# A change to a kernel

A Trainium2 kernel in raw Bass. Each change is traced through the code before it is run; then its result is given, and at the end why.

## The inputs

From the reference program:

~~~python
D_MODEL = 1024
BATCH = 1
SEQ = 256
DEPTH = 2
GRID_W = 64
CTX_LEN = 256
EPS = 1e-6
F_FLOOR = 1e-20
N_MOD = 6
HG_WIDTH = 512
HG_HEADS = 4
HG_DIM = HG_WIDTH // HG_HEADS
CHUNK = 16
SC_WIDTH = 512
SC_HALF = SC_WIDTH // 2
CONV_W = 3
IN_COLS = 5 * HG_WIDTH + 3 * SC_WIDTH
SPLITS = tuple(HG_WIDTH * i for i in range(1, 6)) + (5 * HG_WIDTH + SC_WIDTH, 5 * HG_WIDTH + 2 * SC_WIDTH)
PEER_HEADS = 8
PEER_QDIM = 256
PEER_HALF = PEER_QDIM // 2
N_KEYS = 128
N_EXPERTS = N_KEYS * N_KEYS
PEER_TOPK = 16
PEER_BLOCK = 128
N_MIXERS = 3
N_LAYERS_A = (DEPTH + 2) // N_MIXERS
N_LAYERS_B = (DEPTH + 1) // N_MIXERS
N_LAYERS_C = DEPTH // N_MIXERS
HEAD_DIM = 64
N_HEADS = D_MODEL // (2 * HEAD_DIM)
V_HEAD_DIM = 2 * HEAD_DIM
Q_BLOCK = 128
ROPE_THETA = 10000.0
D_FF = 4 * D_MODEL
HYENA_EMB_DIM = 33
HYENA_FILTER_ORDER = 64
HYENA_SHORT_WIDTH = 3
HYENA_DECAY_TARGET = 1e-2
HYENA_FAST_DECAY_PCT = 0.3
HYENA_SLOW_DECAY_PCT = 1.5
CONV_WIDTH = 31
NORM_EPS = 1e-6
LN_EPS = 1e-5
def setup_inputs(seed=0):
    out = dict(first_inputs(seed))
    for name, value in second_inputs(seed + 1).items():
        if name != "x":
            out[name + "_2"] = value
    return out
def setup_inputs(seed=0):
    import zlib
    import numpy as np
    out = dict(_drawn_inputs(seed))
    spreads = {}
    factors = {'ctx': 15.378,
     'c_ctx': 6.63,
     'norm_mlp_post_2': 2.872,
     'attn_lambda_2': 8.0,
     'attn_subln_2': 21.499,
     'hy_b_in_2': 4.31,
     'hy_b_short_2': 5.367,
     'hy_filt_freq_2': 3.697,
     'hy_b_out_2': 64.0,
     'norm_mix_pre_2': 2.779,
     'norm_mix_post_2': 2.839}
    for name, (base, spread) in spreads.items():
        noise = np.random.default_rng([zlib.crc32(name.encode()), seed]).standard_normal(out[name].shape)
        drawn = base * np.exp(spread * noise) if base else spread * noise
        out[name] = jnp.asarray(drawn.astype(out[name].dtype))
    for name, factor in factors.items():
        out[name] = (out[name] * factor).astype(out[name].dtype)
    return out
~~~

## The kernel

This version passes the check below. Parts that the changes do not touch are left out, as marked.

~~~python
from contextlib import ExitStack
import itertools
import numpy as np
import concourse.bass as bass
from concourse import mybir
from concourse.alu_op_type import AluOpType as ALU
ACT = mybir.ActivationFunctionType
AX = mybir.AxisListType.X
F32 = mybir.dt.float32
F32R = mybir.dt.float32r
U32 = mybir.dt.uint32
U8 = mybir.dt.uint8
P = 128
T = 256
NT = T // P
D = 1024
KT = D // P
# ... lines 18 to 43 left out
class Linear:
    def __init__(self, src, n, g0, e0, gens, split, m0, count):
        self.src, self.n, self.g0, self.e0, self.gens = src, n, g0, e0, gens
        self.split, self.m0 = split, m0
        self.count = count
def program(nc, A, out):
# ... lines 50 to 58 left out
    with ctx:
        ring = sb("ring", [P, 2, KT, CW])
# ... lines 61 to 63 left out
        hT = sb("hT", [P, KT, T])
# ... lines 65 to 83 left out
        hT_hi, hT_lo = rounded("hT_hi", [P, KT, T], "hT"), rounded("hT_lo", [P, KT, T], "hB")
# ... lines 85 to 113 left out
        ring_done = sem("ring_done")
# ... lines 115 to 210 left out
        def linear(src, n, gens=None, split=False):
            m0, count = sum(counts[True]), []
            for c in range(n):
                slot = (place[0] + c) % 2
                counts[split][slot] += 1
                count.append(counts[split][slot])
            L = Linear(src, n, place[0], place[1], gens or n, split, m0, count)
# ... lines 218 to 231 left out
        def plan_in(m, l, order, split=False):
            w = chunked(A["w_in"][l])
            L_in[m] = linear(lambda c: w(order[c]), len(order), split=split)
        def plan_out(m, l):
            L_out[m] = linear(chunked(A["w_out"][l]), 2)
        def plan_wq(p, l, split=False):
            L_wq[p] = linear(chunked(A["peer_wq"][l]), 4, split=split)
# ... lines 239 to 253 left out
        L_qkv = linear(chunked(A["attn_w_qkv"]), 6, split=True)
        L_ao = linear(chunked(A["attn_w_out"]), 2)
        L_up, L_down = {}, {}
        L_up[0] = linear(chunked(A["w_mlp_in"][0]), 8, split=True)
        L_down[0] = linear(chunked_deep(A["w_mlp_out"][0]), 8, 2, split=True)
        L_hin = linear(chunked(A["hy_w_in"]), 6, split=True)
        L_hout = linear(chunked(A["hy_w_out"]), 2)
        L_up[1] = linear(chunked(A["w_mlp_in"][1]), 8, split=True)
        L_down[1] = linear(chunked_deep(A["w_mlp_out"][1]), 8, 2, split=True)
        STAGES = [(L_ao, "o_0", "n_m0", L_up[0]), (L_down[0], "m_0", "n_h", L_hin),
# ... lines 264 to 372 left out
        mixT = hT
# ... lines 374 to 511 left out
        def _(sp):
            def chunk(L, c, i, u):
                g = L.g0 + u
                sp.wait_ge(ring_done, i * 2 + (g + 1))
                if L.split:
# ... lines 517 to 529 left out
            def load_rows(name):
                if name in ALT_ROWS:
                    if name == "p_c0":
                        sp.wait_ge(ring_done, L_in[0].g0 + L_in[0].n + 2)
# ... lines 534 to 596 left out
            load_rows("n_x1")
            weights(L_in[3])
            load_rows("n_c1")
            weights(L_in[2])
            load_rows("r_x1")
            sp.dma_start(cs[:, :, :], A["ctx_2"].rearrange("(t p) d -> p t d", p=P)).then_inc(ctx2_in, 16)
            weights(L_out[3])
            peer_weights("p_x1", 2)
            modulation(3)
            modulated(3)
            load_rows("n_kv")
            weights(L_kv)
            load_rows("final")
            load_rows("n_q")
            weights(L_qkv)
            load_rows("o_0")
            weights(L_ao)
            load_rows("n_m0")
            weights(L_up[0])
            load_rows("m_0")
            load_rows("n_h")
            weights(L_down[0])
            weights(L_hin)
            load_rows("o_1")
            weights(L_hout)
            load_rows("n_m1")
            weights(L_up[1])
            load_rows("m_1")
            weights(L_down[1])
        @block.tensor
        def _(pe):
            pe.sem_inc(ring_done, 2)
            def enter(L, u, i=0, e=None):
                g = L.g0 + u
                if L.split:
                    pe.wait_ge(low_done, i * (2 * QUARTERS) + QUARTERS * (L.m0 + u + 1))
                else:
                    pe.wait_ge(ring_full[g % 2], i * 16 + 16 * L.count[u])
                if e is not None:
                    pe.wait_ge(bank_free, i * 2 + (e + 1))
                return g % 2
            def tokens_chunk(s, e, lhs, k0=0, first=True, last=True):
                for t in range(NT):
                    for k in range(KT):
                        mm = pe.matmul(ps[:, 2 * (e % 2) + t, :], lhs[:, k0 + k, t * P:(t + 1) * P],
                                       ring[:, s, k, :], start=first and k == 0, stop=last and k == KT - 1)
                mm.then_inc(ring_done, 1)
            def features_chunk(s, e, rhs):
                for b in range(4):
                    o = ps[:, 2 * (e % 2) + b // 2, (b % 2) * T:(b % 2 + 1) * T]
                    for k in range(KT):
                        mm = pe.matmul(o, ring[:, s, k, b * P:(b + 1) * P], rhs[:, k, :],
                                       start=k == 0, stop=k == KT - 1)
                mm.then_inc(ring_done, 1)
            def split_products(out_, stationary, moving, first, last):
                pe.matmul(out_, stationary[0], moving[0], start=first, stop=False)
                pe.matmul(out_, stationary[0], moving[1], start=False, stop=False)
                return pe.matmul(out_, stationary[1], moving[0], start=False, stop=last)
            def split_tokens_chunk(s, e, lhs, k0, first, last):
                for t in range(NT):
                    for k in range(KT):
                        ts = slice(t * P, (t + 1) * P)
                        mm = split_products(ps[:, 2 * (e % 2) + t, :], [x[:, k0 + k, ts] for x in lhs],
                                            [w[:, s, k, :] for w in (w_hi, w_lo)], first and k == 0, last and k == KT - 1)
                mm.then_inc(ring_done, 1)
            def split_features_chunk(s, e):
                for b in range(4):
                    o = ps[:, 2 * (e % 2) + b // 2, (b % 2) * T:(b % 2 + 1) * T]
                    for k in range(KT):
                        mm = split_products(o, [w[:, s, k, b * P:(b + 1) * P] for w in (w_hi, w_lo)],
                                            [x[:, k, :] for x in (hT_hi, hT_lo)], k == 0, k == KT - 1)
                mm.then_inc(ring_done, 1)
            def features(L, rhs, c0=0):
                if L.n - c0 >= 4 and (L.n - c0) % 2 == 0:
                    with pe.Fori(0, (L.n - c0) // 2) as i:
                        for u in range(2):
                            s = enter(L, c0 + u, i, L.e0 + c0 + u)
                            if L.split:
                                split_features_chunk(s, L.e0 + u)
                            else:
                                features_chunk(s, L.e0 + c0 + u, rhs)
                else:
                    for c in range(c0, L.n):
                        features_chunk(enter(L, c, 0, L.e0 + c), L.e0 + c, rhs)
            def tokens(L, lhs):
                if L.n >= 4:
                    with pe.Fori(0, L.n // 2) as i:
                        for u in range(2):
                            s = enter(L, u, i, L.e0 + u)
                            if L.split:
                                split_tokens_chunk(s, L.e0 + u, (hT_hi, hT_lo), 0, True, True)
                            else:
                                tokens_chunk(s, L.e0 + u, lhs)
                else:
                    for c in range(L.n):
                        tokens_chunk(enter(L, c, 0, L.e0 + c), L.e0 + c, lhs)
            def turn_quarter(src, r, q, bank):
                t, half = q // 2, q % 2
                for j in range(4):
                    k = 4 * half + j
                    mm = pe.transpose(ps[:, bank, j * P:(j + 1) * P], src[:, t, k * P:(k + 1) * P], ident[:, :])
                mm.then_inc(tr_done, 1)
            def turn(name, src, ready, value):
                r = turn_no[name]
                for t in range(NT):
                    pe.wait_ge(ready, value(t))
                    if r:
                        pe.wait_ge(tr_out, 4 * r)
                    for half in range(2):
                        turn_quarter(src, r, 2 * t + half, 4 + 2 * t + half)
            def turned(name):
                pe.wait_ge(tr_out, 4 * (turn_no[name] + 1))
                if name in parts_of:
                    pe.wait_ge(tr_low, 4 * (low_no[name] + 1))
            def turn_norm(name):
                turn(name, norm_buf[name], normed, lambda t: NT * norm_no[name] + t + 1)
                turned(name)
            def turn_pieces(name, src, ready, value, slot):
                r = turn_no[name]
                for t in range(NT):
                    yield slot + t
                    pe.wait_ge(ready, value(t))
                    for half in range(2):
                        q = 2 * t + half
                        pe.wait_ge(tr_out, 4 * r + max(q - 1, 0))
                        turn_quarter(src, r, q, 4 + half)
                yield slot + NT
                turned(name)
            def turn_norm_pieces(name, slot):
                yield from turn_pieces(name, norm_buf[name], normed, lambda t: NT * norm_no[name] + t + 1, slot)
            def turn_tile(name, src, t):
                r = turn_no[name]
                pe.wait_ge(normed, NT * norm_no[name] + t + 1)
                pe.wait_ge(tr_out, 4 * r)
                for half in range(2):
                    turn_quarter(src, r, 2 * t + half, 4 + 2 * t + half)
            def tile_turned(name, t):
                pe.wait_ge(tr_out, 4 * turn_no[name] + 2 * t + 2)
            def modulation0(lo, hi):
                for L, c in L_mod0[lo:hi]:
                    s = enter(L, 0, 0, L.e0)
                    for k in range(KT):
                        mm = pe.matmul(ps[0:2, 2 * (L.e0 % 2), :], condS[:, k, 0:2], ring[:, s, k, :],
                                       start=k == 0, stop=k == KT - 1)
                    mm.then_inc(ring_done, 1)
            def modulation(l):
                L = L_mod[l]
                for c in range(L.n):
                    o = ps[0:2, 2 * ((L.e0 + c) % 2), :]
                    for half in range(2):
                        yield MOD_AT[l] + 2 * c + half
                        if half == 0:
                            s = enter(L, c, 0, L.e0 + c)
                        for k in range(4 * half, 4 * half + 4):
                            mm = pe.matmul(o, condS[:, k, 2 * (l // 2):2 * (l // 2) + 2], ring[:, s, k, :],
                                           start=k == 0, stop=k == KT - 1)
                    mm.then_inc(ring_done, 1)
            def out_of(h):
                return ps[:, 4 + h // 2, (h % 2) * T:(h % 2 + 1) * T]
            def attend(m, heads):
                for h in heads:
                    for st in range(NT):
                        mm = pe.matmul(out_of(h), ivN[:, st, h * P:(h + 1) * P], att[:, st, h, :], start=st == 0,
                                       stop=m == 0 and st == NT - 1)
                    if m != 0:
                        pe.matmul(out_of(h), states[:, 0, h, :], QF[:, h, :], start=False, stop=False)
                        mm = pe.matmul(out_of(h), states[:, 1, h, :], QB[:, h, :], start=False, stop=True)
# ... lines 764 to 793 left out
            def first_queries(p, t):
                L = L_wq[p]
                s = enter(L, 0) if t == 0 else L.g0 % 2
                for b in range(4):
                    o = ps[:, 2 * (L.e0 % 2) + t, b * P:(b + 1) * P]
                    for k in range(KT):
                        mm = pe.matmul(o, ring[:, s, k, b * P:(b + 1) * P], hT[:, k, t * P:(t + 1) * P],
                                       start=k == 0, stop=k == KT - 1)
                mm.then_inc(query_mm if t == 0 else ring_done, 1)
# ... lines 803 to 846 left out
            def mixer0():
                L = L_in[0]
                def part(c, lo, hi):
                    e = L.e0 + c
                    s = enter(L, c, 0, e) if lo == 0 else (L.g0 + c) % 2
# ... lines 852 to 863 left out
                    if hi == 4:
                        mm.then_inc(ring_done, 1)
# ... lines 866 to 882 left out
                for c in range(2):
                    enter(L, c, 0, L.e0 + c)
                    out_part(0, c, 0, CONV + SCAN, True, True).then_inc(tile_mm, 1)
                pe.wait_ge(mix_ready, 2)
                out_part(0, 0, 1, CONV + SCAN, True, True).then_inc(ring_done, 1)
                turn_tile("p_c0", hA, 0)
                out_part(0, 1, 1, CONV + SCAN, True, True).then_inc(ring_done, 1)
# ... lines 890 to 898 left out
            def front_pieces(m):
                L, times, n = L_in[m], TIMES[m], {1: 1, 3: 2}[m]
                for c in range(8):
                    e = L.e0 + c
                    for b in range(4):
                        yield times.chunk[c][b]
                        if b == 0:
                            s = enter(L, c, 0, e)
                        if c == 3:
                            t = b // 2
                            for k in range(4 * (b % 2), 4 * (b % 2) + 4):
                                mm = pe.matmul(ps[:, 2 * (e % 2) + t, :], hT[:, k, t * P:(t + 1) * P], ring[:, s, k, :],
                                               start=k == 0, stop=k == KT - 1)
                        else:
                            o = ps[:, 2 * (e % 2) + b // 2, (b % 2) * T:(b % 2 + 1) * T]
                            for k in range(KT):
                                mm = pe.matmul(o, ring[:, s, k, b * P:(b + 1) * P], hT[:, k, :],
                                               start=k == 0, stop=k == KT - 1)
                    mm.then_inc(ring_done, 1)
# ... lines 918 to 922 left out
            def out_pieces(L, slot):
                for c in range(2):
                    e = L.e0 + c
                    for b in range(4):
                        yield slot + 2 * c + b // 2
                        if b == 0:
                            s = enter(L, c, 0, e)
# ... lines 930 to 933 left out
                    mm.then_inc(ring_done, 1)
# ... lines 935 to 947 left out
            def query(p, c, b):
                L = L_wq[p]
                e = L.e0 + c
                s = enter(L, c, 0, e) if b == 0 else (L.g0 + c) % 2
                o = ps[:, 2 * (e % 2) + b // 2, (b % 2) * T:(b % 2 + 1) * T]
                for k in range(KT):
                    mm = pe.matmul(o, ring[:, s, k, b * P:(b + 1) * P], hT[:, k, :], start=k == 0, stop=k == KT - 1)
                if b == 3:
                    mm.then_inc(ring_done, 1)
# ... lines 957 to 991 left out
            def kv_pieces():
                L = L_kv
                for c in range(4):
                    e = L.e0 + c
                    for b in range(4):
                        yield KV + 5 + 4 * c + b
                        if b == 0:
                            s = enter(L, c, 0, e)
                        t = b // 2
                        for k in range(4 * (b % 2), 4 * (b % 2) + 4):
                            mm = pe.matmul(ps[:, 2 * (e % 2) + t, :], hT[:, k, t * P:(t + 1) * P], ring[:, s, k, :],
                                           start=k == 0, stop=k == KT - 1)
                    mm.then_inc(ring_done, 1)
                yield from turn_pieces("kc", kcN, bank_free, lambda t: L_kv.e0 + 2 + 2, KV + 23)
            def attention():
                for j in range(2):
                    scores(j)
                for j in range(NT * AH):
                    h, par = j // NT, j % 2
                    if j + 2 < NT * AH:
                        scores(j + 2)
                    pe.wait_ge(a_ready, j + 1)
                    for kt in range(4):
                        mm = pe.transpose(ps[:, par, kt * P:(kt + 1) * P], prob[:, par, 0, kt * P:(kt + 1) * P], ident[:, :])
                    mm.then_inc(a_turned, 1)
                    pe.wait_ge(a_out, j + 1)
                    if j >= 2:
                        pe.wait_ge(ao_norm, j - 1)
                    for kt in range(4):
                        mm = pe.matmul(ps[:, 2 + par, 0:P], aT[:, par, kt, :], vN[:, kt, h * P:(h + 1) * P],
                                       start=kt == 0, stop=kt == 3)
                    mm.then_inc(ao_mm, 1)
            def scores(j):
                h, t = j // NT, j % NT
                b = 4 + 2 * (j % 2)
                if j >= 2:
                    pe.wait_ge(s_exp, 2 * (j - 1))
                for half in range(2):
                    ds_ = slice(half * AD, (half + 1) * AD)
                    mm = pe.matmul(ps[:, b + half, :], qT[ds_, h, t * P:(t + 1) * P], kT[ds_, h, :], start=True, stop=True)
                mm.then_inc(s_mm, 1)
            def out_tokens(L):
                for t in range(NT):
                    for c in range(2):
                        s = (L.g0 + c) % 2
                        if t == 0:
                            enter(L, c)
                        if c == 0:
                            pe.wait_ge(bank_free, L.e0 + t + 1)
                        for k in range(KT):
                            mm = pe.matmul(ps[:, tile_banks(L, t) + c, :], hT[:, k, t * P:(t + 1) * P], ring[:, s, k, :],
                                           start=k == 0, stop=k == KT - 1)
                        if t == NT - 1:
                            mm.then_inc(ring_done, 1)
                    if t == 0:
                        mm.then_inc(y_mm, 1)
            def down_part(L, c, t):
                s, g = (L.g0 + c) % 2, c // 2
                ts = slice(t * P, (t + 1) * P)
                for k in range(KT):
                    mm = split_products(ps[:, tile_banks(L, t) + c % 2, :], [x[:, KT * g + k, ts] for x in (hid_hi, hid_lo)],
                                        [w[:, s, k, :] for w in (w_hi, w_lo)], g == 0 and k == 0, g == 3 and k == KT - 1)
                return mm
            def down(i):
                L = L_down[i]
                for c in range(6):
                    enter(L, c)
                    pe.wait_ge(hid, 8 * i + 2 * (c // 2) + 2)
                    for t in range(NT):
                        if c == 0:
                            pe.wait_ge(bank_free, L.e0 + t + 1)
                        mm = down_part(L, c, t)
                    mm.then_inc(ring_done, 1)
                enter(L, 6)
                pe.wait_ge(hid, 8 * i + 8)
                down_part(L, 6, 0)
                enter(L, 7)
                down_part(L, 7, 0).then_inc(y_mm, 1)
                down_part(L, 6, 1).then_inc(ring_done, 1)
                down_part(L, 7, 1).then_inc(ring_done, 1)
            def split_features_tile(s, e, t):
                ts = slice(t * P, (t + 1) * P)
                for b in range(4):
                    o = ps[:, 2 * (e % 2) + b // 2, (b % 2) * T + t * P:(b % 2) * T + (t + 1) * P]
                    for k in range(KT):
                        mm = split_products(o, [w[:, s, k, b * P:(b + 1) * P] for w in (w_hi, w_lo)],
                                            [x[:, k, ts] for x in (hT_hi, hT_lo)], k == 0, k == KT - 1)
                return mm
            def tile_split(name, t):
                tile_turned(name, t)
                pe.wait_ge(tr_low, 4 * low_no[name] + 2 * t + 2)
# ... lines 1083 to 1091 stand in the diff
                        pe.wait_ge(k_out, 2 * n + part)
                    for ft in range(NT):
                        for c in range(2):
                            for tt in range(NT):
                                mm = pe.matmul(ps[:, 4 + 2 * ft + c, :], basis[:, part, tt, ft * P:(ft + 1) * P],
                                               srcs[part](tt, c), start=tt == 0, stop=tt == NT - 1)
                    mm.then_inc(k_mm, 1)
            def filters():
                yield FILTERS + 1
                pe.wait_ge(filt_in, 16 * N_FILTER_TABS)
                for j in range(3):
                    if j:
                        yield FILTERS + 1 + 3 * j
                        pe.wait_ge(f_sin, j)
                    n_in = EMB if j == 0 else ORDER
                    pe.matmul(ps[0:ORDER, 0, 0:T], f_w[0:n_in, j, :], (f_emb if j == 0 else f_hid)[0:n_in, :],
                              start=True, stop=True).then_inc(f_mm, 1)
                for t in range(NT):
                    yield FILTERS + 10 + t
                    if t == 0:
                        pe.wait_ge(f_sin, 3)
                    else:
                        pe.wait_ge(f_taps, 1)
                    for c in range(4):
                        mm = pe.matmul(ps[:, c, :], f_hid[0:ORDER, t * P:(t + 1) * P], f_out[0:ORDER, c * 512:(c + 1) * 512],
                                       start=True, stop=True)
                    mm.then_inc(f_h, 1)
                for part in range(2):
                    for ft in range(NT):
                        yield FILTERS + 14 + 2 * part + ft
                        if ft == 0:
                            pe.wait_ge(f_pm, 1)
                            if part:
                                pe.wait_ge(k_out, 1)
                        for c in range(2):
                            for tt in range(NT):
                                mm = pe.matmul(ps[:, 2 * ft + c, :], f_dft[:, part, tt, ft * P:(ft + 1) * P],
                                               taps[:, tt, part * D + c * 512:part * D + (c + 1) * 512],
                                               start=tt == 0, stop=tt == NT - 1)
                    mm.then_inc(k_mm, 1)
                yield FILTERS + 18
                pe.wait_ge(k_out, 2)
            def early_mods():
                yield 14
                modulation0(10, 11)
                yield 15
                modulation0(11, 12)
            def context_tile():
                yield FIRST_PAIRS - 1
                pe.wait_ge(scan_ready, 3)
                turn_tile("n_c1", hA, 0)
            pe.wait_ge(cond_ready, 1)
            modulation0(0, 8)
            pe.wait_ge(consts_in, 16 * N_CONSTS)
            turn_norm("n_c0")
            mixer0()
            weave(0, FIRST_PAIRS, segment,
                  itertools.chain(peer_pieces(0, 1), early_mods(), turn_norm_pieces("n_x0", TIMES[1].turn), front_pieces(1)),
                  level_pieces(1),
                  itertools.chain(back_pieces(1), turn_norm_pieces("p_x0", POST + 3), peer_pieces(1, 0),
                                  modulation(1), modulation(2), filters(),
                                  turn_norm_pieces("n_x1", TIMES[3].turn), front_pieces(3)), level_pieces(3),
                  context_tile())
            turn_tile("n_c1", hA, 1)
            turned("n_c1")
            for c in range(3):
                e = L_in[2].e0 + c
                s = enter(L_in[2], c, 0, e)
                if c < 2:
                    split_features_chunk(s, e)
                else:
                    split_tokens_chunk(s, e, (hT_hi, hT_lo), 0, True, True)
            for c in range(2):
                enter(L_out[3], c, 0, L_out[3].e0 + c)
                out_part(3, c, 0, CONV, True, False)
            pe.wait_ge(scan_ready, 4)
            make_states(1, ivN1)
            for t in range(NT):
                attend_tile(3, t, 6 + t)
            for t in range(NT):
# ... lines 1172 to 1178 left out
            for c in range(2):
                out_part(3, c, 1, SCAN, False, True).then_inc(ring_done, 1)
# ... lines 1181 to 1192 left out
            tokens(L_qkv, hT)
# ... lines 1194 to 1228 left out
        def _(act):
# ... lines 1230 to 1245 left out
            def chunk_there(L, c):
                act.wait_ge(ring_done, L.g0 + c + 3)
# ... lines 1248 to 1267 left out
            def turn_parts(name):
# ... lines 1269 to 1272 left out
                else:
                    turn(name, hT)
            def after(L, c):
                if L.split and c + 2 < L.n:
# ... lines 1277 to 1287 left out
            def norm_pieces(name, slot, turn=None):
                yield slot
                root(0)
                yield from turn_pieces(name, hT, turn or slot + 3)
# ... lines 1292 to 1346 left out
            def turn_tile(name, t):
                root_tile(t)
                for half in range(2):
                    turn_copy(name, hT, 2 * t + half, 4 + 2 * t + half)
# ... lines 1351 to 1492 left out
            def y_root_tile(k, t):
# ... lines 1494 to 1498 left out
                else:
                    act.wait_ge(ring_done, L.g0 + L.n + 2)
# ... lines 1501 to 1514 left out
            def out_stage(k):
                _, _, name, N = STAGES[k]
# ... lines 1517 to 1521 left out
                split_high(N, 0, (0, 1, 2))
                y_root_tile(k, 1)
                turn_tile_high(name, 0)
                split_high(N, 0, (3,))
                x_root_tile(k, 1)
                turn_tile_high(name, 1)
                split_high(N, 1)
# ... lines 1529 to 1610 left out
            turn("ao", hT)
# ... lines 1612 to 1638 left out
        def _(dve):
# ... lines 1640 to 1694 left out
            def gated_tile(name, L, dst, tmp, t, done):
                dve.wait_ge(vec_full, rows_in[name])
                for c in range(2):
# ... lines 1698 to 1700 left out
                    else:
                        dve.wait_ge(ring_done, L.g0 + c + 3)
# ... lines 1703 to 1755 left out
            def after(L, c):
                if L.split and c + 2 < L.n:
                    split_low(L, c + 2)
            def add_bias(L, c, chunk_no, count):
                dve.wait_ge(ring_done, L.g0 + c + 3)
# ... lines 1761 to 1798 left out
            def gated_chunk(name, L, c, tmp):
# ... lines 1800 to 1802 left out
                dve.wait_ge(ring_done, L.g0 + c + 3)
# ... lines 1804 to 1822 left out
            def add_out_bias(t):
# ... lines 1824 to 1826 left out
                else:
                    dve.wait_ge(ring_done, L.g0 + L.n + 2)
# ... lines 1829 to 1856 left out
            def out_stage(k):
                _, own, name, N = STAGES[k]
# ... lines 1859 to 1869 left out
                split_low(N, 0, (0, 1, 2))
# ... lines 1871 to 1874 left out
                split_low(N, 0, (3,))
                turn_low(name, (2, 3))
                rows_done(name)
                split_low(N, 1)
# ... lines 1879 to 2384 left out
            dve.tensor_tensor(hT[:, :, :], vg, x0, ALU.mult).then_inc(vv_ready, 1)
# ... lines 2386 to 2389 left out
        def _(pool):
# ... lines 2391 to 2418 left out
            pool.wait_ge(ring_done, L_down[0].g0 + L_down[0].n + 2)
# ... lines 2420 to 2496 left out
~~~

## The check

Each version is built for the chip and then run in the instruction-level simulator with its race detector on. The run must end, and the outputs must be finite and agree with the reference within bounds. A version can fail by a data race, a semaphore race, a deadlock, NaN or inf, wrong values, a read of memory that it has not written, or a refusal by the build. The simulator fills memory that was never written with NaN and refuses most reads of bytes that still belong to an earlier tile.

## Change 1, to the kernel above

~~~diff
--- before.py
+++ after.py
@@ -1083,9 +1083,14 @@
             def next_features(k):
                 L, _, name, N = STAGES[k]
                 turn_tile(name, hA, 0)
+                s = enter(N, 0, 0, N.e0)
+                tile_split(name, 0)
+                split_features_tile(s, N.e0, 0)
                 turn_tile(name, hA, 1)
+                tile_split(name, 1)
+                split_features_tile(s, N.e0, 1).then_inc(ring_done, 1)
                 turned(name)
-                features(N, hT, 0)
+                features(N, hT, 1)
             def spectrum(basis, srcs, n):
                 for part in range(2):
                     if n or part:
~~~

### Trace

1. The diff has one hunk, in `next_features(k)` on the tensor queue.
   - An `enter(N, 0, 0, N.e0)` goes between the two `turn_tile` calls. It touches `low_done` and `bank_free`.
   - `tile_split(name, 0)` and `split_features_tile(s, N.e0, 0)` follow it. They touch `tr_out`, `tr_low`, `w_hi/w_lo`, `hT_hi/hT_lo` and banks 2*(e%2) and the one above.
   - After tile 1's turn, the same pair runs for t=1, with one `ring_done` increment.
   - `features(N, hT, 0)` becomes `features(N, hT, 1)`.

2. Can the early `enter` hang? It waits `low_done >= QUARTERS*(m0+1)`, all quarters of chunk 0. ACT's `out_stage` issues `split_high(N, 0, (0,1,2))`, `y_root_tile(k, 1)`, `turn_tile_high(name, 0)`, `split_high(N, 0, (3,))`, and only later `turn_tile_high(name, 1)`. DVE issues `split_low(N, 0, (3,))` before `turn_low(name, (2, 3))`. Chunk 0's last quarter therefore precedes work needing the tile-1 transposes. Lines 1871 to 1874 are left out. The printed order shows no cycle.

3. Is tile 0 ready when read? `tile_split(name, 0)` waits `tr_out >= 4*turn_no + 2` and `tr_low >= 4*low_no + 2`, two of four pieces each. For t=1 the counts are +4. High and low halves are both covered. Tile 1's transposes use banks 6 and 7, away from banks 0 to 3.

4. Does the tile-wise accumulation survive the bank flags? For t=0, b=0 writes columns 0:128 and b=1 writes 256:384 of one bank. For t=1 they write 128:256 and 384:512. The Trainium skill's PSUM page says the start flag clears bits over the bank and leaves data. Each region's 24 products finish before another start in that bank, so every sum is complete. Operands have K=128, M=128, N=128, all legal.

5. Counts: chunk 0 gives one `ring_done` increment at its last product, when both tiles are done. The remaining call gives one per chunk from 1. For N.n=8 that is 1+7=8; for N.n=6, 1+5=6. SP's `ring_done` wait of g+1 (chunk g-2 finished, given the initial 2) stays matched.

6. Which branch does `features(N, hT, 1)` take? The test is `L.n - c0 >= 4 and (L.n - c0) % 2 == 0`. For L_up, 8-1=7 is odd. For L_hin, 6-1=5 is odd. Both take the `else` branch. Before the change 8 and 6 were even and entered the `Fori`, where `if L.split` picks `split_features_chunk`.

7. What does `else` run? `for c in range(c0, L.n): features_chunk(enter(L, c, 0, L.e0 + c), L.e0 + c, rhs)`, with no test of `L.split`.
   - First trip c=1: slot (g0+1)%2, banks 2*((e0+1)%2) and the next.
   - Middle trip c=4 and last c=7 (or 5) do likewise, with correct parity and waits of QUARTERS*(m0+c+1).
   - Each product is `ring[:, s, k, ...]` times `hT[:, k, :]`, one product instead of three.

8. Could that be an equivalent full-precision product? That needs hT to hold the whole activation. These stages fill parts: `turn_tile_high(name, 0)` and `turn_low`. The declaration is `rounded("hT_hi", [P, KT, T], "hT")`, with hT_lo tied to "hB". The body of `rounded` is left out. If the third argument names the storage, hT holds only the rounded high half and the low half in hB is never multiplied. If hT_hi has its own storage, hT keeps an older activation. Neither reading supplies the high-plus-low sum.

9. Is the plain read itself a race or an unwritten read? `enter` waits for `low_done` of chunk c, which follows its load if the split reads ring. SP's refill waits on PE's completion of chunk c through `ring_done`. `turned(name)` orders the hT parts, and hT has been written by earlier turns. No race follows from the printed lines.

10. How large is the effect? Seven of eight up-projection chunks in both MLPs and five of six Hyena input chunks lose the low activation part, or use stale data. The kernel pays for three products there, which suggests its bounds need the low half. The bounds are not printed, so the aliased case could still fit inside them. Waits, counts and banks of the tile-wise chunk 0 close; the odd remainder dispatching to the non-split product is certain on every schedule. Finite but wrong outputs are the forecast, with some room for a loose tolerance.

Verdict before the run: it gives wrong values (chance of passing: 21 in 100).

### Result

The version read memory that it had not written, or went out of bounds.

~~~text
RuntimeError: Attempt to read data for sbuf tensor ring (id: 6) accessed memory that's potentially conflicting with
  - w_lo_51 (line 56, 
~~~

## Trying a fix

Step 7 found the fault: the `else` branch of `features` runs `features_chunk` for a split `N`. Its `ring` operand is the message's `ring` read, in likely conflict with split storage, `w_lo_51` (line 56 belongs to that entry). The `else` of `tokens` has the same latent slip.

~~~diff
--- before.py
+++ after.py
@@ -678,5 +678,9 @@
                 else:
                     for c in range(c0, L.n):
-                        features_chunk(enter(L, c, 0, L.e0 + c), L.e0 + c, rhs)
+                        s = enter(L, c, 0, L.e0 + c)
+                        if L.split:
+                            split_features_chunk(s, L.e0 + c)
+                        else:
+                            features_chunk(s, L.e0 + c, rhs)
             def tokens(L, lhs):
                 if L.n >= 4:
@@ -690,5 +694,9 @@
                 else:
                     for c in range(L.n):
-                        tokens_chunk(enter(L, c, 0, L.e0 + c), L.e0 + c, lhs)
+                        s = enter(L, c, 0, L.e0 + c)
+                        if L.split:
+                            split_tokens_chunk(s, L.e0 + c, (hT_hi, hT_lo), 0, True, True)
+                        else:
+                            tokens_chunk(s, L.e0 + c, lhs)
             def turn_quarter(src, r, q, bank):
                 t, half = q // 2, q % 2
~~~

Chunks 1 onward now read `w_hi`, `w_lo`, `hT_hi` and `hT_lo`, with the same waits, banks and one `ring_done` increment each, so the stale `ring` read is gone. Chunk 0 is still computed by tile. The remaining risk is an ordering in the left-out lines of `out_stage`, such as a tile-0 turn that comes after work needing tile 1, or a larger instruction stream from the unrolled chunks. The printed counts close, so a pass is likely. Chance of passing: 85 in 100.

The patched version passed the check.

The pass confirms that the `else` branch of `features` was the fault, and cures it: chunks 1 onward take the split product, and chunk 0 stays tile-wise (the patched version was not run on a chip). The hunk in `tokens` is not proven: the printed call, `tokens(L_qkv, hT)`, has six chunks and takes the `Fori`. The left-out orderings named as a risk in the forecast brought no failure.

## Why change 1 failed

The rule, from the check and the message, is that the simulator refuses most reads, under the old name, of bytes which now belong to another tensor. The message names `w_lo_51` in conflict with the read of `ring`; the lines that declare `w_lo` are left out, so the shared bytes rest on the message. Before the change both counts were even, so the `Fori` body with its `if L.split:` kept `ring` out of these products. A chip (not run) has no such name check in this code; it would likely multiply low weight parts as if they were weights, giving wrong values.

The trace in hindsight. Steps 6 and 7 found the right branch and the missing `L.split` test. Step 9 then went wrong. It asked whether the plain read was unwritten or raced, and closed on the `ring` refill and on "hT has been written by earlier turns". It assumed that `ring` still owned its bytes after the split.

Step 8 had already raised shared storage for `hT`, from `rounded("hT_hi", [P, KT, T], "hT")`, but used it only to argue about precision. If the third argument names the storage, reading `hT` after `hT_hi` is written is likely refused as well. The same question was never put to `ring` against `w_hi` and `w_lo`, the operands that every split product takes in its place.

Step 10 therefore ranked wrong values first, and allowed that a loose tolerance might pass them. The refusal comes before any output is compared. Step 8's doubt about `hT` also left out the weights: the plain product likely takes low weight parts, a far larger error than a dropped low term.

To carry over. When a change sends a split linear down another branch, check that the branch reads the split tensors, and ask of every plain name it reads (`ring` as well as `hT`) whether a rounded copy now owns those bytes.
